# A change to a kernel

A Trainium2 kernel in Tile. Each change is traced through the code before it is run; then its result is given, and at the end why.

## The inputs

From the reference program:

~~~python
D_MODEL = 1024
BATCH = 1
SEQ = 256
DEPTH = 1
CHUNK = 64
Q_BLOCK = 128
RMS_EPS = 1e-6
ROPE_THETA = 10000.0
MAX_STREAM_OFFSET_CHUNKS = 512
DA_HEADS = 8
DA_HEAD_DIM = 64
DA_QK_WIDTH = DA_HEADS * 2 * DA_HEAD_DIM
DA_V_DIM = 2 * DA_HEAD_DIM
DA_V_WIDTH = DA_HEADS * DA_V_DIM
MLA_HEADS = 8
MLA_Q_RANK = 384
MLA_KV_RANK = 256
MLA_NOPE_DIM = 128
MLA_ROPE_DIM = 64
MLA_V_DIM = 128
MLA_QK_DIM = MLA_NOPE_DIM + MLA_ROPE_DIM
MLA_V_WIDTH = MLA_HEADS * MLA_V_DIM
IN_SPLITS = (DA_QK_WIDTH, DA_QK_WIDTH, DA_V_WIDTH, MLA_Q_RANK, MLA_KV_RANK, MLA_ROPE_DIM,
             D_MODEL, D_MODEL)
IN_COLS = sum(IN_SPLITS)
D_FF = ((8 * D_MODEL // 3 + 255) // 256) * 256
DEPTH_2 = 2
N_MIXERS = 2
N_RET_LAYERS = (DEPTH_2 + N_MIXERS - 1) // N_MIXERS
N_SB_LAYERS = DEPTH_2 // N_MIXERS
PLE_DIM = 256
D_FF_2 = 2816
FFN_RES_WEIGHT = 0.5
RET_HEADS = 4
RET_DK = D_MODEL // RET_HEADS
RET_QK = RET_HEADS * RET_DK
RET_DV = 2 * RET_DK
RET_V = RET_HEADS * RET_DV
RET_CHUNK = 128
def setup_inputs(seed=0):
    out = dict(first_inputs(seed))
    for name, value in second_inputs(seed + 1).items():
        if name != "x":
            out[name + "_2"] = value
    return out
def setup_inputs(seed=0):
    import zlib
    import numpy as np
    out = dict(_drawn_inputs(seed))
    spreads = {}
    factors = {'q_a_norm': 5.659,
     'kv_a_norm': 3.984,
     'lambda_q1': 2.746,
     'lambda_k1': 7.796,
     'lambda_q2': 8.0,
     'lambda_k2': 3.137,
     'da_subln': 4.724}
    for name, (base, spread) in spreads.items():
        noise = np.random.default_rng([zlib.crc32(name.encode()), seed]).standard_normal(out[name].shape)
        drawn = base * np.exp(spread * noise) if base else spread * noise
        out[name] = __import__('jax').numpy.asarray(drawn.astype(out[name].dtype))
    for name, factor in factors.items():
        out[name] = (out[name] * factor).astype(out[name].dtype)
    return out
~~~

## The kernel

This version passes the check below. Parts that the changes do not touch are left out, as marked.

~~~python
import math
from contextlib import ExitStack
import numpy as np
import concourse.bass as bass
import concourse.tile as tile
from concourse import mybir
from concourse._compat import with_exitstack
F32 = mybir.dt.float32
F32R = mybir.dt.float32r
I32 = mybir.dt.int32
AF = mybir.ActivationFunctionType
ALU = mybir.AluOpType
AX = mybir.AxisListType
PSUM = bass.MemoryType.PSUM
P = 128
T = 256
D = 1024
KT = D // P
FF = 2816 // P
EPS = 1e-6
GN_EPS = 1e-5
NEG = -1e30
LAMBDA_INIT = 0.8 - 0.6 * math.exp(-0.3 * 0)
DA_SCALE = 64.0**-0.5
MLA_SCALE = 192.0**-0.5
SB_SCALE = 128.0**-0.5
MAGIC = 12582912.0
C1 = 6.28125
C2 = float(np.float32(math.floor((2 * math.pi - C1) * 2**20) / 2**20))
C3 = float(np.float32(2 * math.pi - C1 - C2))
PI_IN = 3.1415925
CHUNK = 2048
SUB = 512
WB = 12
REST_AT = 7
WARM = 8
NORM_AT = {1: (2, 4), 4: (7,)}
FILL_LATENTS = (24, 28)
FILL_DA, FILL_MLA = (30, 48, 26), (8, 10, 10)
FILL_RET = (30, 40)
FILL_STICK = (10, 10, 24)
TURN_AT = 3
WCOLS = 4204 * P
HIDDEN = ((0, 4), (4, 8), (8, 12), (12, 16), (16, 20), (20, 22))
R_MIX, R_FFN, R_G2 = 0, 1, 2
V_MIX_PRE, V_MIX_POST, V_FFN_PRE, V_FFN_POST = 0, 8, 16, 24
V_QA, V_KVA, V_SUBLN, V_GN, V_G2 = 32, 35, 37, 38, 54
NV = 54 + 2 * 8 * 8
# ... lines 49 to 56 left out
    for at in (192, 448):
# ... lines 58 to 72 left out
        at = 256 * h
# ... lines 74 to 76 left out
class Weights:
    def __init__(self):
        self.parts = []
    def __call__(self, at, n=P):
        for c0, c1, hi, lo in self.parts:
            if c0 <= at and at + n <= c1:
                return hi[:, at - c0 : at - c0 + n], lo[:, at - c0 : at - c0 + n]
        raise ValueError((at, n))
class Filler:
    def __init__(self):
        self.tasks, self.done = [], set()
    def add(self, key, task, when=lambda: True):
        self.tasks.append([key, task, when, False])
    def step(self):
        for t in self.tasks:
            if t[3] or t[2]():
                t[3] = True
                try:
                    n = next(t[1])
                except StopIteration:
                    self.tasks.remove(t)
# ... lines 98 to 102 left out
    def fill(self, n):
        while n > 0:
            got = self.step()
            if not got:
                return
            n -= got
    def until(self, key):
        while key not in self.done:
            assert self.step(), (key, [t[0] for t in self.tasks])
class Build:
    def __init__(self, ctx, tc, aps):
        self.ctx, self.tc, self.nc = ctx, tc, tc.nc
        self.aps = aps
        self.plan = []
        self.at = 0
        pool = lambda name, bufs, **k: ctx.enter_context(tc.tile_pool(name=name, bufs=bufs, **k))
# ... lines 119 to 125 left out
        self.psm = pool("psm", 4, space=PSUM)
        self.psa = pool("psa", 4, space=PSUM)
        self.filler, self.behind, self.late = Filler(), None, []
        self.later = None
    def chunk(self, blocks, each=None):
# ... lines 131 to 134 left out
        r = self.raw.tile([P, CHUNK], F32, name="w_raw", tag="r")
        w = self.aps["w"][self.at : self.at + P * n].rearrange("(p n) -> p n", p=P)
        self.at += P * n
        if each is None:
            nc.sync.dma_start(r[:, :n], w)
        ends = np.cumsum([len(cols) for *_, cols in blocks]).tolist()
        pieces = -(-n // SUB)
        W, c0 = Weights(), 0
        for i in range(pieces):
            c1 = min(e for e in ends if e * pieces >= n * (i + 1))
            hi = self.hip.tile([P, SUB], F32R, name="w_hi", tag="a")
            lo = self.lop.tile([P, SUB], F32R, name="w_lo", tag="b")
            m = c1 - c0
            if each is not None:
                each(i)
                nc.sync.dma_start(r[:, c0:c1], w[:, c0:c1])
            nc.scalar.copy(hi[:, :m], r[:, c0:c1])
            nc.vector.tensor_sub(lo[:, :m], r[:, c0:c1], hi[:, :m].bitcast(F32))
            W.parts.append((c0, c1, hi, lo))
            c0 = c1
        return W
    def mm3(self, ps, w, x, start, stop):
        nc = self.nc
        mm = lambda a, b, **k: nc.tensor.matmul(ps, a, b, skip_group_check=True, **k)
        mm(w[0], x[0], start=start, stop=False)
        mm(w[0], x[1], start=False, stop=False)
        self.behind = mm(w[1], x[0], start=False, stop=stop).ins
    def mat(self, *a, **k):
        steps = self.mat_steps(*a, **k)
        while True:
            try:
                next(steps)
            except StopIteration as e:
                return e.value
    def mat_steps(self, specs, X, nk, each=None, then=None, avail=None):
        n = len(specs)
        mm = lambda *a, **k: self.nc.tensor.matmul(*a, skip_group_check=True, **k)
        ps = [self.main_ps() for _ in range(0, n, 2)]
        outs = [ps[i // 2][:, i % 2, :] for i in range(n)]
        steps = -(-nk * n * P // CHUNK)
        per = -(-nk // steps)
        for k0 in range(0, nk, per):
            ks = range(k0, min(nk, k0 + per))
            W = self.chunk([(name, lead, k, cols) for k in ks for name, lead, cols in specs], each)
            for k in ks:
                while avail is not None and avail() <= k:
                    yield 0
                hi, lo = X[0][:, k, :], X[1][:, k, :]
                w = [W(((k - k0) * n + i) * P) for i in range(n)]
                for i in range(n):
                    mm(outs[i], w[i][0], hi, start=k == 0 and i % 2 == 0, stop=False)
                    mm(outs[i], w[i][1], hi, start=False, stop=False)
                for i in range(n):
                    self.behind = mm(outs[i], w[i][0], lo, start=False, stop=k == nk - 1).ins
                if then is not None and k in NORM_AT[n]:
                    next(then, None)
                yield 3 * n
        return ps
    def columns(self, name, X, nk, first):
        spec = lambda m: (name, (0,), range(m * P, (m + 1) * P))
        for m in range(4):
            yield m, first[m // 2][:, m % 2, :]
        per = max(1, CHUNK // (nk * P))
        for m in range(4, KT):
            i = (m - 4) % per
            if i == 0:
                W = self.chunk([(*spec(x)[:2], k, spec(x)[2]) for x in range(m, m + per) for k in range(nk)])
            ps = self.main_ps()[:, 0, :]
            for k in range(nk):
                x = (X[0][:, k, :], X[1][:, k, :])
                self.mm3(ps, W((i * nk + k) * P), x, k == 0, k == nk - 1)
            yield m, ps
    def tokens(self, parts, X, nk, banks, groups, before=(None, None)):
        width = sum(len(cols) for *_, cols in parts)
        starts = np.cumsum([0] + [len(cols) for *_, cols in parts]).tolist()
        per = CHUNK // width
        for g in groups:
            at = {}
            for i in range(0, len(g), per):
                W = self.chunk([(name, lead, k, cols) for k in g[i : i + per] for name, lead, cols in parts])
                at.update({k: (W, x * width) for x, k in enumerate(g[i : i + per])})
            for b in range(2):
                if g is groups[0] and before[b] is not None:
                    before[b]()
                left = len(parts) * len(g)
                for j, (*_, cols) in enumerate(parts):
                    for k in g:
# ... lines 222 to 225 left out
                        if left == TURN_AT:
                            self.turn_at = self.behind
                yield b, g is groups[-1]
    def banks(self, pool, tag, n=512):
        return [[pool.tile([P, 512], F32, name="ps", tag=tag)[:, :n] for _ in range(2)] for _ in range(2)]
    def split(self, src, hi, lo, scale=None):
        nc = self.nc
        if scale is None:
            nc.scalar.copy(hi, src)
            nc.vector.tensor_sub(lo, src, hi.bitcast(F32))
        else:
            nc.scalar.activation(hi, src, AF.Copy, scale=scale)
            nc.vector.scalar_tensor_tensor(lo, src, scale, hi.bitcast(F32), op0=ALU.mult, op1=ALU.subtract)
    def sumsq(self, n, tile):
        nc = self.nc
        ss = self.psa.tile([P, 2], F32, name="ss", tag="a")
        acc = self.tmp.tile([P, T], F32, name="acc", tag="acc", bufs=1)
        for i in range(n):
            src = tile(i)
            sq = acc if i == 0 else self.tmp.tile([P, T], F32, name="sq", tag="sq")
            nc.scalar.activation(sq, src, AF.Square)
            if i:
                nc.gpsimd.tensor_add(acc, acc, sq)
            yield i, src
        for b in range(2):
            nc.tensor.matmul(
                ss[:, b : b + 1], acc[:, b * P : (b + 1) * P], self.ones[:, 0:1],
                start=b == 0, stop=b == 1, skip_group_check=True,
            )
        self.ss = ss
    def power(self, v, n):
        r = self.sm.tile([P, n], F32, name="r", tag=f"r{n}", bufs=4)
        self.nc.gpsimd.tensor_tensor(r, v, self.mhalf[:, :n], op=ALU.pow)
        return r
    def rstd(self, n, scale=1.0):
        v = self.sm.tile([P, 2], F32, name="v", tag="v")
        self.nc.vector.tensor_scalar(v, self.ss, scale / n, EPS, op0=ALU.mult, op1=ALU.add)
        return self.power(v, 2)
    def bcast(self, r):
        nc = self.nc
        rb = self.psa.tile([P, T], F32, name="rb", tag="a")
        for b in range(2):
            nc.tensor.matmul(
                rb[:, b * P : (b + 1) * P], r[:, b : b + 1].to_broadcast([P, P]), self.ident, start=True, stop=True
            )
        return rb
    def bcast_sb(self, r, tag, out=None):
        rb = self.bcast(r)
        if out is None:
            out = self.sm.tile([P, T], F32, name="rbs", tag=tag, bufs=1)
        self.nc.scalar.copy(out, rb)
        return out
    def halves(self):
        return [self.act.tile([P, KT, T], F32R, name=f"x_{x}", tag=f"x{x}") for x in ("hi", "lo")]
    def prenorm(self, g):
        nc = self.nc
        hi, lo = self.halves()
        pieces = iter(range(KT))
        def each(_):
            i = next(pieces)
            if i == REST_AT:
                self.loads()
            if i >= KT // 2:
                return
            k = 2 * i
            at = slice(k * P, (k + 2) * P)
            nc.sync.dma_start(self.h[:, :, at], self.aps["x"].rearrange("p (b d) -> p b d", b=2)[:, :, at])
            pt = self.psa.tile([P, 2, T], F32, name="xt", tag="a")
            for i in range(2):
                for b in range(2):
                    src = self.h[:, b, (k + i) * P : (k + i + 1) * P]
                    nc.tensor.transpose(pt[:, i, b * P : (b + 1) * P], src, self.ident)
            for i in range(2):
                gk = g[:, k + i : k + i + 1]
                if k + i == 0:
                    nc.vector.tensor_scalar_mul(hi[:, k, :], pt[:, i, :], gk)
                else:
                    nc.scalar.activation(hi[:, k + i, :], pt[:, i, :], AF.Copy, scale=gk)
            for i in range(2):
                self.last = nc.vector.scalar_tensor_tensor(
                    lo[:, k + i, :], pt[:, i, :], g[:, k + i : k + i + 1], hi[:, k + i, :].bitcast(F32),
                    op0=ALU.mult, op1=ALU.subtract,
                ).ins
        def rest():
            self.r = self.sm.tile([P, 2], F32, name="R", tag="R")
            for b in range(2):
                self.norm(b, self.r, 1.0)
            yield
            with self.at_pe():
                rb = self.bcast(self.r)
            self.rbs = self.sm.tile([P, T], F32, name="rbs", tag="rbs", bufs=1)
            nc.scalar.copy(self.rbs, rb)
        return (hi, lo), rest(), each
    def rms(self, sums, c):
        v = self.sm.tile([P, 1], F32, name="v1", tag="v1")
        self.nc.vector.tensor_scalar(v, sums[:, 0:1], sums[:, 1:2], c * EPS, op0=ALU.add, op1=ALU.add)
        return self.power(v, 1)
    def end_tile(self, name, n):
        pool, tag = self.ends[name] if isinstance(self.ends, dict) else (self.ends, name)
        return pool.tile([P, n], F32, name=name, tag=tag)
    def square(self, src, out, scale):
        sq = self.tmp.tile([P, 512], F32, name="sq", tag="sq")
        self.nc.scalar.activation(sq, src, AF.Square, scale=scale, accum_out=out)
    def residual(self, b, srcs, gains, c, scale):
        nc = self.nc
        with self.urgent():
            s = self.sm.tile([P, 2], F32, name="s2", tag="s2")
            og = self.end_tile("og", D).rearrange("p (j n) -> p j n", j=2)
            for j, src in enumerate(srcs):
                self.square(src, s[:, j : j + 1], math.sqrt(c / D) / scale)
                if j:
                    r = self.rms(s, c)
                nc.vector.tensor_mul(og[:, j, :], src, gains[:, j * 512 : (j + 1) * 512])
            if scale != 1.0:
                r1, r = r, self.sm.tile([P, 1], F32, name="r1", tag="r1s")
# ... lines 341 to 344 left out
    def features(self, b, X, g, R, c):
        nc = self.nc
        with self.urgent():
            tiles = []
            for j in range(2):
                pt = self.psa.tile([P, 4, P], F32, name="xt", tag="a")
                with self.tc.issue_after(self.turn_at):
                    for i in range(4):
                        k = 4 * j + i
                        nc.tensor.transpose(pt[:, i, :], self.h[:, b, k * P : (k + 1) * P], self.ident)
                tiles += [(4 * j + i, pt[:, i, :]) for i in range(4)]
            half = lambda x, k: X[x][:, k, b * P : (b + 1) * P]
            for k, t in tiles:
                a = nc.scalar.activation(half(0, k), t, AF.Copy, scale=g[:, k : k + 1])
            for k, t in tiles:
                v = nc.vector.scalar_tensor_tensor(
                    half(1, k), t, g[:, k : k + 1], half(0, k).bitcast(F32), op0=ALU.mult, op1=ALU.subtract
                )
        self.late.append(lambda: self.behind_tiles(a.ins, v.ins, lambda: self.norm(b, R, c)))
        if b and self.later is not None:
            self.late.append(lambda f=self.later: self.behind_tiles(a.ins, v.ins, f))
            self.later = None
    def behind_tiles(self, a, v, f):
        with self.tc.issue_after(a), self.tc.issue_after(v):
            f()
    def norm(self, b, R, c):
        s = self.sm.tile([P, 2], F32, name="s2", tag="s2")
        for j in range(2):
            self.square(self.h[:, b, j * 512 : (j + 1) * 512], s[:, j : j + 1], math.sqrt(c / D))
        self.nc.gpsimd.tensor_copy(R[:, b : b + 1], self.rms(s, c))
    def settle(self):
        while self.late:
            self.late.pop(0)()
    def next_stage(self, g, c=1.0):
        X = self.halves()
        R = self.sm.tile([P, 2], F32, name="R", tag="R")
        return X, R, [lambda b=b: self.features(b, X, g, R, c) for b in range(2)]
    def gain_row(self, i):
        t = self.end_tile("gr", D)
        self.nc.gpsimd.dma_start(t, self.aps["rows"][i : i + 1, :].to_broadcast([P, D]))
        return t
    def end_stage(self, name, lead, Y, nk, row, c=1.0, first=None, pend=()):
        gains = self.gain_row(row)
        half = lambda j: (name, lead, range(j * 512, (j + 1) * 512))
        if first is None:
            parts, tail = [half(0), half(1)], 4
            banks = self.banks(self.psm, "m")
        else:
            parts, tail = [half(1)], 8
            new = [self.main_ps() for _ in range(2)]
            banks = [[t.rearrange("p a t -> p (a t)")] for t in new]
        per = CHUNK // (512 * len(parts))
        ks = list(range(nk))
        groups = [ks[i : min(i + per, nk - tail)] for i in range(0, nk - tail, per)] + [ks[nk - tail :]]
        pend = list(pend)
        for b, done in self.tokens(parts, Y, nk, banks, groups):
            while pend:
                pend.pop(0)()
            if done:
                self.residual(b, [first[b], banks[b][0]] if first else banks[b], gains, c, 1.0)
    def vec(self, at, n):
        return self.vecs[:, at : at + n]
    def scaled(self, at, n, c):
        t = self.const.tile([P, n], F32, name=f"g{at}", tag=f"g{at}")
        self.nc.vector.tensor_scalar_mul(t, self.vec(at, n), c)
        return t
    def setup(self):
        nc, const, aps = self.nc, self.const, self.aps
        self.h = self.act.tile([P, 2, D], F32, name="h", tag="h")
        self.h0 = self.h.rearrange("p b d -> p (b d)").rearrange("p (k t) -> p k t", k=KT)
        self.vecs = const.tile([P, NV], F32, name="vecs")
        self.kc = const.tile([P, NK], F32, name="kc")
        nc.scalar.dma_start(self.kc[:, :P], aps["kc"][:, :P])
        nc.scalar.dma_start(self.vecs[:, :KT], aps["vecs"][:, :KT])
        self.pos = self.tmp.tile([P, T], I32, name="pos", tag="s")
        self.lam = self.tmp.tile([P, 4 * 64], F32, name="lam", tag="s")
        self.ident = self.kc[:, K_ID : K_ID + P]
        self.ones = const.tile([P, P], F32, name="ones")
        nc.vector.memset(self.ones, 1.0)
        dummy = self.psa.tile([P, P], F32, name="dummy", tag="a")
        for _ in range(WARM):
            nc.tensor.matmul(dummy, self.ones, self.ones, start=True, stop=True)
        self.mhalf = const.tile([P, 2], F32, name="mhalf")
        nc.vector.memset(self.mhalf, -0.5)
    def loads(self):
        nc, aps = self.nc, self.aps
        nc.sync.dma_start(self.kc[:, P:], aps["kc"][:, P:])
        nc.sync.dma_start(self.pos, aps["pos1"].to_broadcast([P, T]))
        nc.sync.dma_start(self.vecs[:, KT:], aps["vecs"][:, KT:])
        nc.sync.dma_start(self.lam, aps["lam"].to_broadcast([P, 4 * 64]))
    def setup_more(self):
        nc, const, aps = self.nc, self.const, self.aps
        mk = self.tmp.tile([1, 4 * P], F32, name="mk", tag="sq")
        nc.gpsimd.dma_start(mk, aps["mk"])
        masks = self.rounded(const, "masks", mk)
        self.q0, self.k1 = masks[:, 0:P], masks[:, P:]
        self.cos1, self.sin1 = self.rope_table("1", self.pos, self.kc[:, K_F1 : K_F1 + 1], const)
        lt = self.lam
        pr = self.tmp.tile([P, 2, 64], F32, name="pr", tag="a")
        l4 = lt.rearrange("p (a b) -> p a b", a=4)
        nc.vector.tensor_mul(pr, l4[:, 0:2, :], l4[:, 2:4, :])
        sm = self.sm.tile([P, 2], F32, name="lsum", tag="v")
        nc.vector.tensor_reduce(sm, pr, axis=AX.X, op=ALU.add)
        le = self.sm.tile([P, 2], F32, name="lexp", tag="v")
        with self.tc.issue_after(self.last_sin):
            nc.scalar.activation(le, sm, AF.Exp)
        self.nlam = const.tile([P, 1], F32, name="nlam")
        nc.vector.tensor_sub(self.nlam, le[:, 1:2], le[:, 0:1])
        nc.vector.tensor_scalar_add(self.nlam, self.nlam, -LAMBDA_INIT)
    def rounded(self, pool, name, src):
        t = pool.tile(list(src.shape), F32R, name=name)
        self.nc.vector.tensor_copy(t, src)
        return t
    def rope_table(self, n, pos, freq, pool):
        nc, tmp = self.nc, self.tmp
        V = nc.vector
        t = lambda tag: tmp.tile([P, T], F32, name=f"t{tag}", tag=tag)
# ... lines 462 to 476 left out
        for name, x in (("cos", m), ("sin", ang)):
            out.append(pool.tile([P, T], F32, name=f"{name}{n}", tag=name))
            self.last_sin = nc.scalar.activation(out[-1], x, AF.Sin).ins
        return out
    def rope_scaled(self, c, s, rb, pool, tag):
        nc = self.nc
        cr, sr = [pool.tile([P, T], F32, name=x, tag=x + tag, bufs=1) for x in ("cr", "sr")]
        nc.vector.tensor_mul(cr, c, rb)
        nc.vector.tensor_mul(sr, s, rb)
        return cr, sr
    def rope(self, ps, cs, out, stack=False):
# ... lines 488 to 490 left out
        t1 = self.ph.tile([P, 2, T], F32, name="t1", tag="ra")
        t2 = self.ph.tile([P, 2, T], F32, name="t2", tag="rb")
        nc.vector.tensor_mul(t1, ps, wide(c))
        nc.vector.tensor_mul(t2, ps, wide(s))
        if not stack:
            nc.vector.tensor_sub(out[:, 0, :], t1[:, 0, :], t2[:, 1, :])
            nc.vector.tensor_add(out[:, 1, :], t1[:, 1, :], t2[:, 0, :])
            return
        x2 = self.ph.tile([P, T], F32, name="x2", tag="rc")
        nc.vector.tensor_add(x2, t1[:, 1, :], t2[:, 0, :])
        nc.vector.tensor_sub(out, wide(t1[:, 0, :]), wide(t2[:, 1, :]))
        for g in range(4):
            to = 32 * (g ^ 1)
            nc.sync.dma_start(out[to : to + 32, g % 2, :], x2[32 * g : 32 * g + 32, :])
    def main_ps(self):
        return self.psm.tile([P, 2, T], F32, name="ps", tag="m")
    def ffn(self, X, R, before, names, lead, row, c):
        nc = self.nc
        gate, up, down = names
        A = [self.big.tile([P, FF, T], F32R, name=f"a_{x}", tag=f"a{x}") for x in ("hi", "lo")]
        pend = []
        def hidden(m0, m1, b, banks):
            n = (m1 - m0) * P
            s = self.big.tile([P, 512], F32, name="s", tag="s", bufs=2)[:, :n]
            a = self.big.tile([P, 512], F32, name="a", tag="a", bufs=2)[:, :n]
            nc.scalar.activation(s, banks[0], AF.Silu, scale=R[:, b : b + 1])
            nc.vector.scalar_tensor_tensor(a, banks[1], R[:, b : b + 1], s, op0=ALU.mult, op1=ALU.mult)
            def turned():
                pt = self.psa.tile([P, 4, P], F32, name="at", tag="a")[:, : m1 - m0, :]
                for i in range(m1 - m0):
                    nc.tensor.transpose(pt[:, i, :], a[:, i * P : (i + 1) * P], self.ident)
                self.split(pt, *[t[:, m0:m1, b * P : (b + 1) * P] for t in A])
            pend.append(turned)
        for m0, m1 in HIDDEN:
            n = (m1 - m0) * P
# ... lines 526 to 535 left out
        with self.tc.tile_pool(name="ends", bufs=1) as self.ends:
            self.end_stage(down, lead, A, FF, row, c, pend=pend)
    def scores(self, Ss, parts):
        mm = self.nc.tensor.matmul
        with self.at_pe():
            for S in Ss:
                mm(S, self.q0, self.k1, start=True, stop=False, skip_group_check=True)
            for b in range(2):
                at = slice(0, P) if b == 0 else slice(P, 3 * P)
                qs, ks = slice(b * P, (b + 1) * P), slice(0, (b + 1) * P)
                for n in range(len(parts[0])):
                    for S, qk in zip(Ss, parts):
                        q, k = qk[n]
                        mm(S[:, at], q[:, qs], k[:, ks], start=False, stop=n == len(parts[0]) - 1, skip_group_check=True)
    def softmax(self, Ss, scale):
        nc = self.nc
        n = len(Ss)
        cols = (slice(0, P), slice(P, 3 * P))
        mx = self.sm.tile([P, 4], F32, name="mx", tag="mx", bufs=3)
        for e, S in enumerate(Ss):
            for b in range(2):
                nc.vector.tensor_reduce(mx[:, 2 * e + b : 2 * e + b + 1], S[:, cols[b]], axis=AX.X, op=ALU.max)
        nm = self.sm.tile([P, 4], F32, name="nm", tag="nm", bufs=3)
        nc.vector.tensor_scalar_mul(nm[:, : 2 * n], mx[:, : 2 * n], -scale)
        p = self.ph.tile([P, 2, 3 * P], F32, name="p", tag="p", bufs=2)
        sums = self.sm.tile([P, 4], F32, name="sums", tag="sums")
        for e, S in enumerate(Ss):
            for b in range(2):
                i = slice(2 * e + b, 2 * e + b + 1)
                nc.scalar.activation(
                    p[:, e, cols[b]], S[:, cols[b]], AF.Exp, bias=nm[:, i], scale=scale, accum_out=sums[:, i]
                )
        rs = self.sm.tile([P, 4], F32, name="rs", tag="rs")
        nc.vector.reciprocal(rs[:, : 2 * n], sums[:, : 2 * n])
        return p, rs
    def transposed(self, p):
        nc = self.nc
        pt = self.psa.tile([P, 3 * P], F32, name="pt", tag="a")
        with self.at_pe():
            for b in range(3):
                nc.tensor.transpose(pt[:, b * P : (b + 1) * P], p[:, b * P : (b + 1) * P], self.ident)
        out = self.ph.tile([P, 3 * P], F32, name="pts", tag="pts", bufs=2)
        nc.scalar.copy(out, pt)
        return out
    def values(self, v, p):
        mm = self.nc.tensor.matmul
        o = self.psa.tile([P, T], F32, name="o", tag="a")
        with self.at_pe():
            mm(o, v[:, 0, :], p[:, 0 : 2 * P], start=True, stop=False, skip_group_check=True)
            mm(o[:, P:], v[:, 1, :], p[:, 2 * P :], start=False, stop=True, skip_group_check=True)
        return o
    def token_steps(self, name, lead, X, nk, cols, avail=None):
        ps = [self.main_ps().rearrange("p a t -> p (a t)") for _ in range(2)]
        for k0 in range(0, nk, 4):
            ks = range(k0, min(nk, k0 + 4))
            W = self.chunk([(name, lead, k, cols) for k in ks])
            for j, k in enumerate(ks):
                while avail is not None and avail() <= k:
                    yield 0
                for b in range(2):
                    x = tuple(t[:, k, b * P : (b + 1) * P] for t in X)
                    self.mm3(ps[b], x, W(j * 512, 512), k == 0, k == nk - 1)
                yield 12
        return ps
    def urgent(self):
        return self.tc.high_priority(100)
    def at_pe(self):
        return self.tc.issue_after(self.behind)
    def values_out(self, v, c, r, pss):
        for b, ps in enumerate(pss):
            self.nc.vector.tensor_scalar_mul(v[:, b, c * 512 : (c + 1) * 512], ps, r[:, b : b + 1])
    def first(self):
        nc, tc = self.nc, self.tc
        X, rest, each = self.prenorm(self.vec(V_MIX_PRE, 8))
        with tc.tile_pool(name="mix", bufs=1) as mix:
            self.ph = mix
            merged = self.mixer(mix, X, rest, each)
            self.ends = {"og": (mix, "oa_h"), "gr": (mix, "ta")}
            self.end_stage("w_o", (0,), merged, KT, R_MIX)
        return self.next_stage(self.vec(V_FFN_PRE, 8))
    def mixer(self, mix, X, rest, each):
        nc = self.nc
        w_in = lambda c0: ("w_in", (0,), range(c0, c0 + P))
        wide = lambda a, n: a[:, None, :].to_broadcast([P, n, T])
        order = (0, 2, 1, 3)
        tile = lambda name, tag=None, bufs=None, dt=F32, n=2: mix.tile([P, n, T], dt, name=name, tag=tag or name, bufs=bufs)
        ta, tb = tile("ta", n=KT), self.h0
        zt = tb
        z4 = self.mat([w_in(3072 + i * P) for i in range(4)], X, KT, each=each)
        def then():
            after = self.last
            next(rest)
            yield
            next(rest, None)
            with self.tc.issue_after(after):
                self.setup_more()
        (z5,) = self.mat([w_in(3072 + 4 * P)], X, KT, then=then())
        r, rbs = self.r, self.rbs
        for i in range(2):
            nc.vector.tensor_mul(zt[:, 2 * i : 2 * i + 2, :], z4[i], wide(rbs, 2))
        nc.vector.tensor_mul(zt[:, 4, :], z5[:, 0, :], rbs)
        cr1 = self.rope_scaled(self.cos1, self.sin1, rbs, mix, "1")
        kr = tile("kr")
        def latent(at, n, gv, tag):
            hi, lo = [tile(f"{tag}_{x}", dt=F32R, n=n) for x in "hl"]
            def part(k):
                self.split(zt[:, at + k, :], hi[:, k, :], lo[:, k, :], self.vec(gv + k, 1))
                return zt[:, at + k, :]
            for _ in self.sumsq(n, part):
                pass
            return (hi, lo), self.rstd(n * P)
        oa = [tile(f"oa_{x}", dt=F32R, n=KT) for x in "hl"]
        va = mix.tile([P, 2, D], F32, name="va", tag="va")
        gsub = self.scaled(V_SUBLN, 1, 1.0 - LAMBDA_INIT)
        F = self.filler = Filler()
        proj, S, T_, V = {}, {}, {}, {}
        count = {"S": 0, "V": 0, "O": 0}
        def da_values(c):
            cols = range(2048 + c * 512, 2048 + (c + 1) * 512)
            self.values_out(va, c, r, (yield from self.token_steps("w_in", (0,), X, KT, cols)))
        def gates(dst, c0, m):
            ps = (yield from self.mat_steps([w_in(c0 + i * P) for i in (m, m + 1)], X, KT))[0]
            z = self.tmp.tile([P, 2, T], F32, name="z", tag="gu")
            nc.vector.tensor_mul(z, ps, wide(rbs, 2))
            nc.scalar.activation(dst[:, m : m + 2, :], z, AF.Tanh, scale=0.5)
        def da_proj(j):
            half = lambda base, o: ("w_in", (0,), [base + (4 * j + s) * 64 + o + i for s in order for i in range(32)])
            ps = yield from self.mat_steps([half(base, o) for base in (0, 1024) for o in (0, 32)], X, KT)
            proj[j] = tile("q", "q", 2), tile("k", "k", 2)
            for x in range(2):
                self.rope(ps[x], cr1, proj[j][x], True)
        def da_scores(h):
            q, k = proj[h // 2]
            Ss = [self.psa.tile([P, 3 * P], F32, name="S", tag="a") for _ in range(2)]
# ... lines 670 to 672 left out
            nc.vector.tensor_scalar_mul(rs[:, 2:4], rs[:, 2:4], self.nlam)
            for b, c in enumerate((slice(0, P), slice(P, 3 * P))):
                nc.vector.tensor_scalar_mul(p[:, 0, c], p[:, 0, c], rs[:, b : b + 1])
                nc.vector.scalar_tensor_tensor(
# ... lines 677 to 679 left out
        def da_out(h, pt):
            o = self.psa.tile([P, 2, P], F32, name="o", tag="a")
            v = va[:, :, h * P : (h + 1) * P]
            with self.at_pe():
                for b, i, j in ((0, 0, 0), (1, 1, 0), (1, 2, 1)):
                    nc.tensor.matmul(o[:, b, :], pt[:, i * P : (i + 1) * P], v[:, j, :], start=j == 0, stop=j == b)
            oo = self.ph.tile([P, 2, P], F32, name="oo", tag="oo", bufs=2)
            v = self.sm.tile([P, 2], F32, name="vs", tag="vs")
            for b in range(2):
                sq = self.ph.tile([P, P], F32, name="sq2", tag="sq2", bufs=2)
                nc.scalar.activation(sq, o[:, b, :], AF.Square, accum_out=v[:, b : b + 1])
            v2 = self.sm.tile([P, 2], F32, name="v2", tag="v2")
# ... lines 692 to 696 left out
        def da_features(h, oo):
            pt = self.psa.tile([P, T], F32, name="ot", tag="a")
            with self.at_pe():
                for b in range(2):
                    nc.tensor.transpose(pt[:, b * P : (b + 1) * P], oo[:, b, :], self.ident)
            self.split(pt, oa[0][:, h, :], oa[1][:, h, :], gsub)
        vb = mix.tile([P, 2, D], F32, name="vb", tag="vb")
        ob, qr = [], {}
        def mla_key():
            cols = [("w_in", (0,), [c0 + i % 32 for i in range(P)]) for c0 in (3712, 3744)]
            self.rope((yield from self.mat_steps(cols, X, KT))[0], cr1, kr, True)
        def mla_rope(t):
            half = lambda o: ("w_uq", (0,), [(4 * t + h) * 192 + 128 + o + i for h in order for i in range(32)])
            ps = (yield from self.mat_steps([half(0), half(32)], CQ, 3))[0]
            qr[t] = tile("qr", f"qr{t}")
            self.rope(ps, crq, qr[t], True)
        def mla_values(c):
            cols = [(4 * c + h) * 256 + 128 + i for h in range(4) for i in range(P)]
            self.values_out(vb, c, rkv, (yield from self.token_steps("w_ukv", (0,), CKV, 2, cols)))
        def mla_proj(j):
            out = []
            for name, width, nk, XX, rr, tag in (("w_uq", 192, 3, CQ, rq, "q"), ("w_ukv", 256, 2, CKV, rkvb, "k")):
                cols = [range(h * width, h * width + P) for h in (2 * j, 2 * j + 1)]
                ps = (yield from self.mat_steps([(name, (0,), c) for c in cols], XX, nk))[0]
                out.append(tile(tag, tag, 2))
                nc.vector.tensor_mul(out[-1], ps, wide(rr, 2))
            proj[4 + j] = out
        def mla_scores(h):
            q, k = proj[4 + h // 2]
            i, base = h % 4 // 2, 64 * (h % 2)
            Ss = [self.psa.tile([P, 3 * P], F32, name="S", tag="a")]
            rows = slice(base, base + 64)
            self.scores(Ss, [[(q[:, h % 2, :], k[:, h % 2, :]), (qr[h // 4][rows, i, :], kr[rows, i, :])]])
            p, rs = self.softmax(Ss, MLA_SCALE)
            for b, c in enumerate((slice(0, P), slice(P, 3 * P))):
                nc.vector.tensor_scalar_mul(p[:, 0, c], p[:, 0, c], rs[:, b : b + 1])
            return p
        def mla_out(h, pt):
            if not ob:
                ob[:] = [self.act.tile([P, KT, T], F32R, name=f"ob_{x}", tag=f"x{x}") for x in ("hi", "lo")]
            o = self.values(vb[:, :, h * P : (h + 1) * P], pt)
            self.split(o, ob[0][:, h, :], ob[1][:, h, :])
        def proj_a(m):
            cols = [("w_proj_a", (0,), range(x * P, (x + 1) * P)) for x in range(m, m + 4)]
            ps = yield from self.mat_steps(cols, oa, KT)
            for x in range(2):
                g = ta[:, m + 2 * x : m + 2 * x + 2, :]
                nc.vector.scalar_tensor_tensor(g, g, 1.0, ps[x], op0=ALU.add, op1=ALU.mult)
        first_b = []
        def proj_b():
            while not ob:
                yield 0
            cols = [("w_proj_b", (0,), range(x * P, (x + 1) * P)) for x in range(4)]
            first_b.extend((yield from self.mat_steps(cols, ob, KT, avail=lambda: count["V"] - 8)))
        F.add("p0", da_proj(0))
        F.add("va0", da_values(0))
# ... lines 753 to 760 left out
        rkvb = self.bcast_sb(rkv, "ckv")
        crq = self.rope_scaled(self.cos1, self.sin1, rq, mix, "q")
        g = iter([gates(d, c0, m) for d, c0 in ((ta, 3776), (tb, 4800)) for m in range(0, KT, 2)])
        pair = lambda j: lambda: count["S"] >= 2 * (j - 1)
# ... lines 765 to 775 left out
        for i in range(8):
            F.add(f"g{i}", next(g))
        for m in (0, 4):
            F.add("pa", proj_a(m), lambda: count["O"] == 8)
        F.add("pb", proj_b())
        def scores(h):
            F.until(f"p{h // 2}")
            if h >= 8:
                F.until("kr")
                F.until(f"r{(h - 8) // 4}")
            with self.urgent():
                S[h] = da_scores(h) if h < 8 else mla_scores(h - 8)
            count["S"] += 1
# ... lines 789 to 813 left out
        mhi, mlo = [mix.tile([P, KT, T], F32R, name=f"m_{x}", tag=t) for x, t in (("h", "va"), ("l", "vb"))]
        for m, ps in self.columns("w_proj_b", ob, KT, first_b):
            t = self.tmp.tile([P, T], F32, name="t", tag="t")
            nc.vector.scalar_tensor_tensor(t, tb[:, m, :], 1.0, ps, op0=ALU.add, op1=ALU.mult)
            t2 = self.tmp.tile([P, T], F32, name="mt", tag="a")
# ... lines 819 to 822 left out
    def retention(self, X, R, before, row):
        tc = self.tc
        with tc.tile_pool(name="ret_u", bufs=1) as up:
            u = [up.tile([P, 16, T], F32R, name=f"u_{x}") for x in "hl"]
            with tc.tile_pool(name="ret", bufs=1) as rt:
                self.ph = rt
                first = self.ret_heads(rt, X, R, before, u)
            with tc.tile_pool(name="ends", bufs=1) as self.ends:
                self.end_stage("ret_w_out_2", (0,), u, 16, row, first=first)
    def first_half(self, name, Y, nk, avail):
        return (yield from self.token_steps(name, (0,), Y, nk, range(512), avail))
    def ret_heads(self, rt, X, R, before, u):
        nc = self.nc
        spec = lambda c0: ("ret_w_in_2", (0,), range(c0, c0 + P))
        F = self.filler = Filler()
        qk, v, sg, s, on = {}, {}, {}, {}, {}
        count = {"T": 0}
        def turned(h, ps):
            qk[h] = [rt.tile([P, 2, T], F32, name=x, tag=x, bufs=2) for x in "qk"]
            for x in range(2):
                self.rope(ps[x], turn, qk[h][x])
        def proj(h):
            cols = [spec(base + h * 256 + o) for base in (0, 1024) for o in (0, P)]
            turned(h, (yield from self.mat_steps(cols, X, KT)))
        def vcols(h):
            return range(2048 + h * 512, 2048 + (h + 1) * 512)
        def values(h):
            values_out(h, (yield from self.token_steps("ret_w_in_2", (0,), X, KT, vcols(h))))
        def values_out(h, ps):
            v[h] = [rt.tile([P, 2, 512], F32R, name=f"v_{x}", tag=f"v_{x}", bufs=2) for x in "hl"]
            for b, p in enumerate(ps):
                self.split(p, v[h][0][:, b, :], v[h][1][:, b, :], R[:, b : b + 1])
        def gate(h):
            cols = range(4096 + h * 512, 4096 + (h + 1) * 512)
            ps = yield from self.token_steps("ret_w_in_2", (0,), X, KT, cols)
            sg[h] = rt.tile([P, 2, 512], F32, name="sg", tag="sg")
            for b in range(2):
                nc.scalar.activation(sg[h][:, b, :], ps[b], AF.Silu, scale=R[:, b : b + 1])
        def gated(h):
            for b in range(2):
                nc.vector.tensor_mul(on[h][:, b, :], on[h][:, b, :], sg[h][:, b, :])
        first = []
        def out_first():
            first.extend((yield from self.first_half("ret_w_out_2", u, 16, lambda: count["T"])))
        def scores(h):
            q, k = qk[h]
            S = self.psa.tile([P, 3 * P], F32, name="S", tag="a")
# ... lines 870 to 875 left out
            kd = rt.tile([P, 256], F32, name="kd", tag="kd")
            nc.gpsimd.dma_start(kd, self.aps["kd"][:, 256 * h : 256 * h + 256])
            w = rt.tile([P, 3 * P], F32, name="s_", tag="p")
            nc.vector.tensor_mul(w[:, 0 : 2 * P], S[:, 0 : 2 * P], kd)
            nc.vector.tensor_mul(w[:, 2 * P :], S[:, 2 * P :], kd[:, 0:P])
            s[h] = [rt.tile([P, 3 * P], F32R, name=f"p_{x}", tag=f"p{x}", bufs=2) for x in "hl"]
            self.split(w, *s[h])
        def outputs(h):
            on[h] = rt.tile([P, 2, 512], F32, name="on", tag="on")
            os_, mv = [], self.sm.tile([P, 2, 2], F32, name="mv", tag="mv")
            sl = lambda t, i: t[:, i * P : (i + 1) * P]
            behind = self.behind
            for b in range(2):
                o = self.psa.tile([P, 512], F32, name="o", tag="a")
# ... lines 890 to 894 left out
                st = self.sm.tile([P, 6], F32, name="st", tag="st")
# ... lines 896 to 898 left out
            vv = self.sm.tile([P, 2], F32, name="vv", tag="v")
# ... lines 900 to 905 left out
        def features(h, i):
            pt = self.psa.tile([P, T], F32, name="ot", tag="a")
            with self.at_pe():
                for b in range(2):
                    nc.tensor.transpose(pt[:, b * P : (b + 1) * P], on[h][:, b, i * P : (i + 1) * P], self.ident)
            c = V_GN + 4 * h + i
            self.split(pt, u[0][:, 4 * h + i, :], u[1][:, 4 * h + i, :], self.vec(c, 1))
            count["T"] += 1
        v0 = [self.main_ps().rearrange("p a t -> p (a t)") for _ in range(2)]
        parts, groups = [("ret_w_in_2", (0,), vcols(0))], [list(range(KT))]
        for _ in self.tokens(parts, X, KT, [[p] for p in v0], groups, before):
# ... lines 917 to 945 left out
    def stick(self, X, R, before, row):
        nc, tc = self.nc, self.tc
        spec = lambda c0: ("sb_w_in_2", (0,), range(c0, c0 + P))
        with tc.tile_pool(name="stick", bufs=1) as sp:
            self.ph = sp
            ks = sp.tile([P, NKS], F32, name="ks")
# ... lines 952 to 957 left out
            v = sp.tile([P, 2, D], F32, name="v")
            oT = [sp.tile([P, KT, T], F32R, name=f"o_{x}") for x in "hl"]
            W3 = 3 * P
            wide3 = lambda name, bufs=2, dt=F32: sp.tile([P, W3], dt, name=name, tag=name, bufs=bufs)
            F = self.filler = Filler()
            qk, z, count = {}, {}, {"V": 0}
            def proj(h):
                ps = yield from self.mat_steps([spec(base + h * P) for base in (0, 1024)], X, KT)
                qk[h] = scaled(ps[0])
            first = []
            def out_first():
                first.extend((yield from self.first_half("sb_w_out_2", oT, KT, lambda: count["V"])))
            def scaled(p):
                out = sp.tile([P, 2, T], F32, name="qk", tag="qk", bufs=3)
                nc.vector.tensor_mul(out, p, self.rbs[:, None, :].to_broadcast([P, 2, T]))
                return out
            def scores(h):
                q = qk[h]
                S = self.psa.tile([P, W3], F32, name="S", tag="a")
# ... lines 977 to 992 left out
            def sums(h):
                zs, lhi, llo = z[h]
                c = self.psa.tile([P, W3], F32, name="c", tag="a")
# ... lines 996 to 1007 left out
            def outputs(h):
                o = self.values(v[:, :, h * P : (h + 1) * P], z[h][0])
                self.split(o, oT[0][:, h, :], oT[1][:, h, :])
                count["V"] += 1
# ... lines 1012 to 1040 left out
            with tc.tile_pool(name="ends", bufs=1) as self.ends:
                self.end_stage("sb_w_out_2", (0,), oT, KT, row, first=first)
    def embed_in(self, i):
        pt = self.tmp.tile([P, SUB], F32, name="pt", tag="sq")
        self.nc.gpsimd.dma_start(pt, self.aps["pT"][:, i * 2 * T : (i + 1) * 2 * T])
        self.split(pt, *self.pe)
    def embed(self, i, e):
        nc = self.nc
        hi, lo = [t.rearrange("p (k t) -> p k t", k=2) for t in self.pe]
        parts = [("ple_w_proj_2", (i,), range(j * 512, (j + 1) * 512)) for j in range(2)]
        banks = self.banks(self.psa, "a")
        for b, _ in self.tokens(parts, (hi, lo), 2, banks, [[0, 1]]):
            for j in range(2):
                nc.scalar.copy(e[:, b, j * 512 : (j + 1) * 512], banks[b][j])
    def ple(self, i, X, R, before, e, row, out=None):
        with self.tc.tile_pool(name="ends", bufs=1) as self.ends:
            self.ple_gate(i, X, R, before, e, row, out)
    def ple_gate(self, i, X, R, before, e, row, out):
# ... lines 1059 to 1063 left out
        for b, done in self.tokens(parts, X, KT, banks, groups, before):
# ... lines 1065 to 1067 left out
            with self.urgent():
                ys = []
                for j in range(2):
                    z = self.ends.tile([P, 512], F32, name="z", tag="z", bufs=2)
# ... lines 1072 to 1080 left out
    def run(self):
# ... lines 1082 to 1086 left out
        with tc.tile_pool(name="big0", bufs=1) as self.big:
# ... lines 1088 to 1090 left out
        p_halves = self.ctx.enter_context(tc.tile_pool(name="p_halves", bufs=1))
        self.pe = [p_halves.tile([P, SUB], F32R, name=f"pe_{x}") for x in "hl"]
        pos = self.tmp.tile([P, T], I32, name="pos", tag="s")
        self.nc.gpsimd.dma_start(pos, self.aps["pos2"].to_broadcast([P, T]))
        self.table2 = self.rope_table("2", pos, self.kc[:, K_F2 : K_F2 + 1], self.const)
        for i in range(2):
            with tc.tile_pool(name=f"big{i}a", bufs=1) as self.big:
# ... lines 1098 to 1101 left out
            with tc.tile_pool(name=f"emb{i}", bufs=1) as emb:
                e = emb.tile([P, 2, D], F32, name="e")
                self.embed(i, e)
                with tc.tile_pool(name=f"big{i}b", bufs=1) as self.big:
# ... lines 1106 to 1108 left out
@with_exitstack
def two_blocks(ctx, tc, aps):
    b = Build(ctx, tc, aps)
    b.run()
    return b.plan
def laid_out(plan, inputs):
    flat = np.empty(WCOLS * P, np.float32)
    at = 0
# ... lines 1117 to 1130 left out
def kernel(**inputs):
# ... lines 1132 to 1154 left out
    aps = {
        k: nc.dram_tensor(f"in_{k}", v.shape, mybir.dt.from_np(v.dtype), kind="ExternalInput").ap()
        for k, v in arrays.items()
    }
    aps["w"] = nc.dram_tensor("in_w", (WCOLS * P,), F32, kind="ExternalInput").ap()
    aps["out"] = nc.dram_tensor("out_0", (P, KT * T), F32, kind="ExternalOutput").ap()
# ... lines 1161 to 1167 left out
~~~

## The check

Each version is built for the chip and then run in the instruction-level simulator with its race detector on. The run must end, and the outputs must be finite and agree with the reference within bounds. A version can fail by a data race, a semaphore race, a deadlock, NaN or inf, wrong values, a read of memory that it has not written, or a refusal by the build. The simulator fills memory that was never written with NaN and refuses most reads of bytes that still belong to an earlier tile. Tile gives a tile its slot at its first write; tiles of one tag take their slots in the order in which the code first writes them, while other ready work may be reordered; a deadlock over slots is found when the kernel is built.

## Change 1, to the kernel above

~~~diff
--- before.py
+++ after.py
@@ -33,8 +33,8 @@
 SUB = 512
 WB = 12
 REST_AT = 7
-WARM = 8
-NORM_AT = {1: (2, 4), 4: (7,)}
+WARM = (8, 5)
+X_AT = (0, 2, 3, 5)
 FILL_LATENTS = (24, 28)
 FILL_DA, FILL_MLA = (30, 48, 26), (8, 10, 10)
 FILL_RET = (30, 40)
@@ -186,8 +186,8 @@
                     mm(outs[i], w[i][1], hi, start=False, stop=False)
                 for i in range(n):
                     self.behind = mm(outs[i], w[i][0], lo, start=False, stop=k == nk - 1).ins
-                if then is not None and k in NORM_AT[n]:
-                    next(then, None)
+                if then is not None:
+                    then(k)
                 yield 3 * n
         return ps
     def columns(self, name, X, nk, first):
@@ -285,16 +285,21 @@
             i = next(pieces)
             if i == REST_AT:
                 self.loads()
-            if i >= KT // 2:
-                return
-            k = 2 * i
-            at = slice(k * P, (k + 2) * P)
-            nc.sync.dma_start(self.h[:, :, at], self.aps["x"].rearrange("p (b d) -> p b d", b=2)[:, :, at])
+            if i in X_AT:
+                k = 2 * X_AT.index(i)
+                at = slice(k * P, (k + 2) * P)
+                nc.sync.dma_start(self.h[:, :, at], self.aps["x"].rearrange("p (b d) -> p b d", b=2)[:, :, at])
+                if i == 0:
+                    turned(0)
+        def turned(k):
             pt = self.psa.tile([P, 2, T], F32, name="xt", tag="a")
             for i in range(2):
                 for b in range(2):
                     src = self.h[:, b, (k + i) * P : (k + i + 1) * P]
-                    nc.tensor.transpose(pt[:, i, b * P : (b + 1) * P], src, self.ident)
+                    self.behind = nc.tensor.transpose(pt[:, i, b * P : (b + 1) * P], src, self.ident).ins
+            if k == 0:
+                with self.at_pe():
+                    self.dummies(WARM[1])
             for i in range(2):
                 gk = g[:, k + i : k + i + 1]
                 if k + i == 0:
@@ -306,6 +311,10 @@
                     lo[:, k + i, :], pt[:, i, :], g[:, k + i : k + i + 1], hi[:, k + i, :].bitcast(F32),
                     op0=ALU.mult, op1=ALU.subtract,
                 ).ins
+        def behind(k):
+            if k % 2 == 0 and k + 2 < KT:
+                with self.at_pe(), self.urgent():
+                    turned(k + 2)
         def rest():
             self.r = self.sm.tile([P, 2], F32, name="R", tag="R")
             for b in range(2):
@@ -315,7 +324,7 @@
                 rb = self.bcast(self.r)
             self.rbs = self.sm.tile([P, T], F32, name="rbs", tag="rbs", bufs=1)
             nc.scalar.copy(self.rbs, rb)
-        return (hi, lo), rest(), each
+        return (hi, lo), rest(), each, behind
     def rms(self, sums, c):
         v = self.sm.tile([P, 1], F32, name="v1", tag="v1")
         self.nc.vector.tensor_scalar(v, sums[:, 0:1], sums[:, 1:2], c * EPS, op0=ALU.add, op1=ALU.add)
@@ -421,11 +430,13 @@
         self.ident = self.kc[:, K_ID : K_ID + P]
         self.ones = const.tile([P, P], F32, name="ones")
         nc.vector.memset(self.ones, 1.0)
-        dummy = self.psa.tile([P, P], F32, name="dummy", tag="a")
-        for _ in range(WARM):
-            nc.tensor.matmul(dummy, self.ones, self.ones, start=True, stop=True)
+        self.dummies(WARM[0])
         self.mhalf = const.tile([P, 2], F32, name="mhalf")
         nc.vector.memset(self.mhalf, -0.5)
+    def dummies(self, n):
+        dummy = self.psa.tile([P, P], F32, name="dummy", tag="a")
+        for _ in range(n):
+            self.nc.tensor.matmul(dummy, self.ones, self.ones, start=True, stop=True)
     def loads(self):
         nc, aps = self.nc, self.aps
         nc.sync.dma_start(self.kc[:, P:], aps["kc"][:, P:])
@@ -606,14 +617,14 @@
             self.nc.vector.tensor_scalar_mul(v[:, b, c * 512 : (c + 1) * 512], ps, r[:, b : b + 1])
     def first(self):
         nc, tc = self.nc, self.tc
-        X, rest, each = self.prenorm(self.vec(V_MIX_PRE, 8))
+        X, rest, *opening = self.prenorm(self.vec(V_MIX_PRE, 8))
         with tc.tile_pool(name="mix", bufs=1) as mix:
             self.ph = mix
-            merged = self.mixer(mix, X, rest, each)
+            merged = self.mixer(mix, X, rest, *opening)
             self.ends = {"og": (mix, "oa_h"), "gr": (mix, "ta")}
             self.end_stage("w_o", (0,), merged, KT, R_MIX)
         return self.next_stage(self.vec(V_FFN_PRE, 8))
-    def mixer(self, mix, X, rest, each):
+    def mixer(self, mix, X, rest, each, behind):
         nc = self.nc
         w_in = lambda c0: ("w_in", (0,), range(c0, c0 + P))
         wide = lambda a, n: a[:, None, :].to_broadcast([P, n, T])
@@ -621,15 +632,15 @@
         tile = lambda name, tag=None, bufs=None, dt=F32, n=2: mix.tile([P, n, T], dt, name=name, tag=tag or name, bufs=bufs)
         ta, tb = tile("ta", n=KT), self.h0
         zt = tb
-        z4 = self.mat([w_in(3072 + i * P) for i in range(4)], X, KT, each=each)
-        def then():
-            after = self.last
-            next(rest)
-            yield
-            next(rest, None)
-            with self.tc.issue_after(after):
-                self.setup_more()
-        (z5,) = self.mat([w_in(3072 + 4 * P)], X, KT, then=then())
+        z4 = self.mat([w_in(3072 + i * P) for i in range(4)], X, KT, each=each, then=behind)
+        def then(k):
+            if k == 2:
+                next(rest)
+            elif k == 4:
+                next(rest, None)
+                with self.tc.issue_after(self.last):
+                    self.setup_more()
+        (z5,) = self.mat([w_in(3072 + 4 * P)], X, KT, then=then)
         r, rbs = self.r, self.rbs
         for i in range(2):
             nc.vector.tensor_mul(zt[:, 2 * i : 2 * i + 2, :], z4[i], wide(rbs, 2))
~~~

### Trace

1. The diff, hunk by hunk.
- Constants: `WARM` becomes `(8, 5)`, `NORM_AT` goes, `X_AT = (0, 2, 3, 5)` is added.
- `mat_steps`: `next(then, None)` at chosen k becomes `then(k)` at every k.
- `prenorm.each`: the x load runs only for i in `X_AT`. The transposes and hi/lo writes move to `turned(k)`, which sets `self.behind` and adds five dummy matmuls for k == 0 (psa tag "a").
- New `behind(k)` calls `turned(k + 2)` under `at_pe()` and `urgent()`. `prenorm` returns it fourth.
- `setup`: the warm-up matmuls move to `dummies(n)`.
- `first` and `mixer`: plumbing. z4 gets `then=behind`, and z5's generator becomes a function of k.

2. How often is `each` called? For z4, n = 4 and nk = 8. `steps` = 4096 / 2048 = 2 and `per` = 4. Each chunk has 16 blocks of 128 = 2048 columns, so `pieces` = 4, which gives eight calls, i = 0..7. `iter(range(KT))` supplies exactly eight values. X_AT maps 0, 2, 3, 5 to k = 0, 2, 4, 6, and each slice `k*P : (k+2)*P` covers two feature blocks of both token blocks. All 1024 columns of `h` are loaded. i = 7 equals `REST_AT`, so `loads()` still runs once.

3. Is every slice of X written in code before a matmul reads it?
- Chunk 1 (i = 0..3): x 0, 2 and 4 are loaded and `turned(0)` writes slices 0 and 1.
- k = 0 reads slice 0, then `behind(0)` runs `turned(2)`, writing 2 and 3. k = 1 reads 1, and `behind(1)` does nothing. k = 2 reads 2, then `turned(4)` writes 4 and 5. k = 3 reads 3.
- Chunk 2 (i = 4..7): x 6 is loaded at i = 5. k = 4 reads 4, then `turned(6)` writes 6 and 7. k = 5, 6, 7 read 5, 6, 7. `behind(6)` has 8 < 8 false.
Each load precedes its `turned`: x 2 at i = 2, x 4 at i = 3, x 6 at i = 5 before k = 4. No read comes ahead of its writer, and dependencies traced in this order give the semaphores.

4. Can the inner names misfire? `each` calls `turned(0)`, defined below it in the same function, and the closure is resolved at call time. The loops over `i` inside `turned` no longer shadow the i of `each`. The branch `k + i == 0` writes `hi[:, k, :]` on VectorE only for slice 0. Slice 1 and the rest go to ScalarE, as before.

5. Is `self.behind` valid wherever `at_pe()` is entered? It starts as `None`. In `turned(0)` four transposes set it before `with self.at_pe()`. In `behind(k)` it is the last lo-half matmul of that k, assigned just above `then(k)`. `at_pe()` is evaluated on entry, so transposes that reassign `self.behind` inside the block do not change the edge target. Each edge points at an earlier instruction. `.ins` is taken from `transpose` where other lines take it from `matmul`, `activation` and vector calls; the Trainium skill (TensorE: Matmul & The Clock Gate) describes a transpose as a MATMUL in transpose mode, so a result of the same kind is the plain reading.

6. Do the psa slots close a cycle? Tag "a" has four slots. First writes run: warm dummy (slot 0), xt0 (1), second dummy (2), xt2 (3), xt4, xt6, then `rb`. xt4 needs a release of the warm dummy, whose only accessors are eight early matmuls on `ones`. xt6 can take xt0's slot, freed once the vector op has written slices 0 and 1 of lo. Neither waits on a later matmul. xt2 is urgent while dummy2 is not, but the first writes of a tag keep code order. dummy2 needs only `ones` and an issue place after xt0's transposes, so xt2 cannot be stuck behind it.

7. Can the dummy matmuls damage a live bank? `[P, P]` F32 is 512 bytes and PSUM tiles are padded to a bank, so dummy2 owns its bank. xt0 is `[P, 2, T]` F32 = 2048 bytes, one whole bank of its own. z4's accumulators sit in psm, two of four slots. By the Trainium skill's PSUM page a `first_mm` clear is limited to its own bank and quadrants, so dummies and transposes interleaved with z4's open groups do not clear z4's bits. Nothing reads a dummy tile.

8. Interleaving transposes between k steps: does it break z4's groups? Two outputs share one psm bank, with `start=k == 0 and i % 2 == 0`, so only the even output starts at k = 0 and later k carry no start. The transposes target psa banks. The accumulation is unchanged.

9. Can the sync queue block itself? The order is x0, w0, w1, x2, w2, x4, w3, w4, x6... by piece. The DMA for w4 may wait for a raw slot; the raw pool's bufs are in the left-out `__init__`. Such a wait would be for the ScalarE copies and subtractions of chunk 1, which need only earlier DMAs and their own slots. Suppose region tracking on `h` were coarse: x6 would then follow xt4's transposes, which follow the k = 2 matmuls, which need chunk 1 only. x6 itself is first needed by `turned(6)`. Every wait runs backwards in code order.

10. Urgency on ScalarE and VectorE: the hi and lo writes of `turned(2)` may be placed earlier, but they depend on xt2, which has its edge behind k = 0. An `issue_after` edge on a TensorE instruction applies to TensorE instructions only. The lo op reads the hi slice just written, a traced dependency. pt is read by both engines in one bank, and the tracker serialises that.

11. z5: n = 1, `steps` = 1, `per` = 8, and `then(k)` is called for 0..7. k = 2 runs both norms up to `yield`. k = 4 runs `bcast` and the copy into `self.rbs`, and `StopIteration` is absorbed by the default, then `setup_more` is traced. The old generator did the same at (2, 4). `self.last` was captured at k = 2 before and is read at k = 4 now, but the printed `norm` and `bcast` do not set it. It is the lo write from `turned(6)`, traced during z4, so the edge points backwards. `self.r` and `self.rbs` exist before `r, rbs = self.r, self.rbs`.

12. Is `h` safe when `zt` overwrites it? `zt` aliases `h` and is written after z5, when all transposes and the norms' squares have been traced. The write-after-read dependencies hold through the same tile.

13. Leftovers: no printed line still uses `NORM_AT` or a scalar `WARM`, and other printed `mat_steps` callers pass no `then`. Left-out lines of `mixer` and `run` are not visible. The starred `*opening` carries two values for `each, behind`. `self.ones` is set before `dummies(8)` reads it. No SBUF is added.

14. Weighing: no fault was found. The riskiest new access is the k = 6 matmul of z4 reading slices written by `turned(6)`, whose x load was pushed to i = 5. It is closed by `if k % 2 == 0 and k + 2 < KT` firing at k = 4, after chunk 2 has issued its loads. The forecast is a pass, with small residual doubt over `.ins` on a transpose and over left-out lines.

Verdict before the run: it passes the check (chance of passing: 92 in 100).

### Result

The version passed the check.

## Why change 1 passed

A near version produced NaN or inf:

~~~text
NonfiniteError: xt_193 has 32768 nan elements, 100%
~~~

From that version to this one:

~~~diff
--- before.py
+++ after.py
@@ -35,4 +35,5 @@
 REST_AT = 7
 WARM = (8, 5)
+X_AT = (0, 2, 3, 5)
 FILL_LATENTS = (24, 28)
 FILL_DA, FILL_MLA = (30, 48, 26), (8, 10, 10)
@@ -285,6 +286,7 @@
             if i == REST_AT:
                 self.loads()
-            if i % 2 == 0:
-                at = slice(i * P, (i + 2) * P)
+            if i in X_AT:
+                k = 2 * X_AT.index(i)
+                at = slice(k * P, (k + 2) * P)
                 nc.sync.dma_start(self.h[:, :, at], self.aps["x"].rearrange("p (b d) -> p b d", b=2)[:, :, at])
                 if i == 0:
~~~

The tightest place is `turned(4)`. For z4 each chunk spans four k and has four pieces, so `each` is called with counter values 0 to 3 before k = 0 and 4 to 7 before k = 4. `behind(2)` calls `turned(4)` inside the first chunk, so columns 512 to 767 of both blocks of `self.h` must be loaded by counter 3. `X_AT = (0, 2, 3, 5)` does that: index 2 is piece 3, the last slot before the matmuls start. The remaining pair loads at 5, before `behind(4)` calls `turned(6)`.

The near version used `if i % 2 == 0` with `slice(i * P, (i + 2) * P)`, loading pairs at 0, 2, 4 and 6. The load for features 4 and 5 was then traced after the transposes that read it, and no dependency makes a reader wait for a later writer. The transposes took NaN-filled `h` into `pt`. The message's 32768 elements, all NaN, equal one `pt[:, i, :]`, 128 by 256, the operand of the hi and lo writes. The message names only an `xt` tile, so that it is the one of `turned(4)` is likely. Features 6 and 7, loaded at 6, still preceded `behind(4)`. The rule comes from the code's order and the simulator's NaN fill.

On a chip. No chip run of this version is shown, and a pass in the simulator leaves that open.

The trace in hindsight. Step 3 decided it: "x 6 at i = 5 before k = 4" and x 4 at i = 3 before `turned(4)`. Step 14 is false where it says "The riskiest new access is the k = 6 matmul": the load for `turned(6)` could move to piece 6 or 7 and still precede `behind(4)`, while the load for `turned(4)` at piece 3 has no piece to spare, and the near version failed there. The result settles the doubts over `.ins` on a transpose and over slots of tag "a". Step 9 leaned on the unseen bufs of the raw pool and step 13 on unseen lines of `mixer` and `run`; the pass covers both in the simulator.

To carry over. When loads and their consumers move to separate callbacks on different counters (pieces and k steps), lay both counters on one traced sequence and check that each load's call precedes its first reader, most carefully at the last piece before a chunk's matmuls.
